# A change to a kernel

A Trainium2 kernel in raw Bass. Each change is traced through the code before it is run; then its result is given, and at the end why.

## The inputs

From the reference program:

~~~python
D_MODEL = 1024
BATCH = 1
SEQ = 256
DEPTH = 2
N_META = 16
N_HEADS = 16
N_KV_HEADS = 4
HEAD_DIM = 64
GROUP = N_HEADS // N_KV_HEADS
WINDOW = 128
BLOCK = 128
ATTN_SCALE = 1.0 / math.sqrt(HEAD_DIM)
Q_DIM = N_HEADS * HEAD_DIM
KV_DIM = N_KV_HEADS * HEAD_DIM
QKV_DIM = Q_DIM + 2 * KV_DIM
NEG_INF = -1e30
NUM_BUCKETS = 32
MAX_EXACT = NUM_BUCKETS // 2
MAX_DISTANCE = 128
RWKV_HEAD = 64
RWKV_HEADS = D_MODEL // RWKV_HEAD
D_DECAY_LORA = 64
D_AAA_LORA = 64
D_GATE_LORA = 160
GN_EPS = 64e-5
D_FF = int(round(8 * D_MODEL / 3 / 256)) * 256
N_EXPERTS = 8
TOP_K = 2
D_FF_EXPERT = 7 * D_MODEL // 2
ALPHA = (2 * DEPTH) ** 0.25
BETA = (8 * DEPTH) ** -0.25
LN_EPS = 1e-5
N_ATTN = (DEPTH + 1) // 2
N_RWKV = DEPTH // 2
kernel_name = "hybrid_swa_sink_rwkv7_moe_deepnorm"
~~~

The reference program's inputs, by name, type and shape:

~~~text
x: float32 [1, 256, 1024]
meta_tokens: float32 [16, 1024]
rel_bias: float32 [32, 16]
ln_mix_g: float32 [2, 1024]
ln_mix_b: float32 [2, 1024]
ln_ffn_g: float32 [2, 1024]
ln_ffn_b: float32 [2, 1024]
attn_w_qkv: float32 [1, 1024, 1536]
attn_b_qkv: float32 [1, 1536]
attn_sinks: float32 [1, 16]
attn_w_o: float32 [1, 1024, 1024]
rwkv_mu: float32 [1, 6, 1024]
rwkv_w0: float32 [1, 1024]
rwkv_w1: float32 [1, 1024, 64]
rwkv_w2: float32 [1, 64, 1024]
rwkv_a0: float32 [1, 1024]
rwkv_a1: float32 [1, 1024, 64]
rwkv_a2: float32 [1, 64, 1024]
rwkv_g1: float32 [1, 1024, 160]
rwkv_g2: float32 [1, 160, 1024]
rwkv_k_k: float32 [1, 1024]
rwkv_k_a: float32 [1, 1024]
rwkv_r_k: float32 [1, 16, 64]
rwkv_w_rkv: float32 [1, 3, 1024, 1024]
rwkv_lnx_g: float32 [1, 1024]
rwkv_lnx_b: float32 [1, 1024]
rwkv_w_o: float32 [1, 1024, 1024]
ffn_w_gu: float32 [1, 1024, 5632]
ffn_w_down: float32 [1, 2816, 1024]
moe_router: float32 [1, 1024, 8]
moe_w_gu: float32 [1, 8, 1024, 7168]
moe_w_down: float32 [1, 8, 3584, 1024]
~~~

## The kernel

This version passes the check below. Parts that the changes do not touch are left out, as marked.

~~~python
from contextlib import ExitStack
import numpy as np
import concourse.bass as bass
from concourse import mybir
from concourse.alu_op_type import AluOpType as ALU
F32, I32 = mybir.dt.float32, mybir.dt.int32
F32R = mybir.dt.float32r
ACT = mybir.ActivationFunctionType
AX = mybir.AxisListType
P = 128
D = 1024
KC = D // P
N_META, SEQ = 16, 256
T = N_META + SEQ
HEADS, KV_HEADS, HD = 16, 4, 64
# ... lines 16 to 18 left out
ALPHA = 4 ** 0.25
LN_EPS, GN_EPS = 1e-5, 64e-5
# ... lines 21 to 27 left out
SL_RKV = SL_DN + FT * KC // TILES
SL_O2 = SL_RKV + 12
# ... lines 30 to 33 left out
KEYS = [[(0, 0, N_META), (1, N_META, 96)], [(0, 0, N_META), (1, N_META, 192)], [(0, 0, N_META), (1, 64, T)]]
# ... lines 35 to 38 left out
V_ROWS = [(2, 0, 0, 0, 16), (2, 16, 0, 64, 64), (2, 80, 1, 0, 48), (3, 0, 1, 48, 80), (3, 80, 4, 0, 16)]
UNITS = [(r // 2, 2 * s + r % 2) for s in range(4) for r in range(6)]
KEPT_K, KEPT_V = 4, 7
# ... lines 42 to 48 stand in the diff
VCOL = {n: KC * i for i, n in enumerate(VECS)}
VCOL["b_k"] = KC * len(VECS)
N_VEC = KC * len(VECS) + 2
ON_SCALAR = ("um", "bk", "xm", "sam", "y")
ON_GPSIMD = ("otm", "ttm0", "ttm")
def recurrence_order():
# ... lines 55 to 57 left out
    for c in range(N_CH):
# ... lines 59 to 66 left out
        parts["sa", c] = halves(["sa"], c), halves(["sam"], c)
        parts["y", c] = halves(["y"], c), halves(["y"], c)
        for i in range(2):
            parts[f"bonus{i}", c] = [("bonus", c, i, 0)], [("bonus", c, i, 0)]
# ... lines 71 to 77 stand in the diff
        if c + 1 < N_CH:
            ahead = [("first", c + 1)] + [("level", c + 1, i) for i in range(len(levels_of(c + 1)))]
        while state or ahead:
            if state:
                order.append(state.pop(0))
# ... lines 83 to 85 left out
    steps = [x for part in order for x in parts[part][1]]
    counts = [{x: n + 1 for n, x in enumerate(y)} for y in
              (pe, [x for x in steps if x[0] not in ON_SCALAR + ON_GPSIMD],
# ... lines 89 to 95 stand in the diff
                                       "root", "k", "kk0", "kk1", "kk2", "a", "kk_e1", "wc", "st"])}
PRE_A = {n: i + 1 for i, n in enumerate(["e1", "em", "square0", "square", "kk", "em_omk", "sqrt"])}
ITEMS = [(x, m) for names, ms in (("wa", (0, 1)), ("g", (0, 1, 2, 3)), ("wa", (2, 3)), ("g", (4, 5, 6, 7)),
                              ("wa", (4, 5, 6, 7))) for m in ms for x in names]
R_BANK = [0, 1, 2, 3, 2, 3, 0, 1]
GROUP = 512
GROUPS = D_FFE // GROUP
SL_GROUP = 4
CAP = 96
# ... lines 105 to 117 left out
MASKS = ["low2", "low2T", "upper_eq", "upper"] + [f"off{b}" for b in LEVELS] + ["eye64"]
def build(nc, A, OUT):
    ctx = ExitStack()
    with ctx:
# ... lines 122 to 127 left out
        with nc.sbuf_tensor("z", [P, KC, T], F32) as z, nc.sbuf_tensor("sq", [P, KC, T], F32) as sq:
            pass
        z_r, sq_r = sb("z_rounded", [P, KC, T], F32R), sb("sq_rounded", [P, KC, T], F32R)
        rstd = sb("rstd", [P, T])
        eye = sb("eye", [P, P])
        ones_d = sb("ones_d", [P, P])
        same_head = sb("same_head", [P, P])
        mean_head = sb("mean_head", [P, P])
        vec = sb("vec", [P, N_VEC])
        wc = sb("wc", [P, KC, N_CH])
        flag = ctx.enter_context(nc.sbuf_tensor("flag", [P, 1], I32))
        with nc.sbuf_tensor("arena", [P, ARENA], F32) as arena, nc.sbuf_tensor("spare", [P, SPARE], F32) as spare:
# ... lines 140 to 145 left out
        PS = ctx.enter_context(nc.psum_tensor("PS", [P, 8, 512], F32))
# ... lines 147 to 155 left out
        masks = carve(0, len(MASKS), CH, memory=spare)
        to_head = carve(len(MASKS) * CH, KC, HEADS, memory=spare)
        from_head = carve(len(MASKS) * CH + KC * HEADS, KC, P, memory=spare)[0:HEADS]
# ... lines 159 to 165 stand in the diff
            return vec[:, VCOL[name]:VCOL[name] + KC].unsqueeze(2).broadcast_to([P, KC, n])
        qx = carve(0, KC, T)
        kx = carve(2176, 2, T + 1)
# ... lines 169 to 171 left out
        bias = carve(4196, HEADS * KN_ALL)
# ... lines 173 to 197 left out
        r_ = carve(0, KC, T)
        k_ = carve(2176, KC, T)
        v_ = carve(4352, KC, T)
        kk = carve(6528, KC, T)
        a_ = carve(8704, KC, T)
        cum = carve(10880, KC, T)
        g_ = carve(13056, KC, T)
        OV = 15232
# ... lines 206 to 211 left out
        mix_hi = [sq_r, rounded("mix_k_hi", 6528, [P, KC, T]), sq_r]
        mix_lo = [rounded("mix_lo", OV, [P, KC, T]), rounded("mix_k_lo", 0, [P, KC, T])]
        mix_lo.append(mix_lo[0])
        omk = carve(1856, KC, memory=spare)
        restart = carve(1856 + KC, 2, T, memory=spare)
        out_hi = rounded("out_hi", 2176, [P, KC, T])
        out_lo = rounded("out_lo", 4352, [P, KC, T])
        e1 = carve(OV + T * KC, KC, T)
# ... lines 220 to 227 left out
        r_kk = arena[:, 0:2 * 6528].rearrange("p (k x) -> p k x", k=2)
# ... lines 229 to 232 left out
        x_hi = sb("x_hi", [P, KC, EXPERTS * CAP], F32R)
        x_lo = sb("x_lo", [P, KC, EXPERTS * CAP], F32R)
# ... lines 235 to 255 left out
        before = next_of(EXPERTS, EXPERTS)
# ... lines 257 to 277 left out
        out_hi_set, out_split = sem("rwkv_out_rounded"), sem("rwkv_out_split")
# ... lines 279 to 310 left out
        r_kept = sem("r_times_decay_kept")
        rk_steps, rk_set = sem("receptance_times_key"), sem("bonus_terms_set")
# ... lines 313 to 315 left out
        c_act, c_pool = sem("chunk_scalar_steps"), sem("chunk_gpsimd_steps")
        gn_dve, gn_act, gn_pe = sem("gn_vector_steps"), sem("gn_scalar_steps"), sem("gn_sums")
# ... lines 318 to 358 left out
        def _(pool):
# ... lines 360 to 362 left out
            pool.dma_start(eye[:, :], A["squares"][:, 0:P]).then_inc(s_early, 16)
# ... lines 364 to 369 left out
            for t, (q0, qn, kn) in enumerate(Q_TILES):
                at = 1
                for s, k0, k1 in KEYS[t]:
                    src = bass.AP(tensor=scratch.tensor, offset=s * LINE + T - q0 - qn + k0,
                                  ap=[[1, qn], [2 * LINE, HEADS], [1, k1 - k0]])
                    pool.dma_start(bias_of(t)[0:qn, :, at:at + k1 - k0], src).then_inc(s_bias[t], 16)
                    at = at + k1 - k0
            pool.wait_ge(qkv_kept, KEPT_V)
            for tile, row, source, first, n in V_ROWS:
                rows = v_tail if source == 4 else vn[:, source, :]
                pool.dma_start(vn[row:row + n, tile, :], rows[first:first + n, :]).then_inc(s_vrows, 16)
            pool.dma_start(ones_d[:, :], A["squares"][:, P:2 * P]).then_inc(s_const, 16)
            pool.dma_start(same_head[:, :], A["squares"][:, 2 * P:3 * P]).then_inc(s_const, 16)
            pool.dma_start(mean_head[:, :], A["squares"][:, 3 * P:4 * P]).then_inc(s_const, 16)
            pool.dma_start(masks[:, :, :], A["masks"]).then_inc(s_const, 16)
            pool.dma_start(to_head[:, :, :], A["to_head"]).then_inc(s_const, 16)
            pool.dma_start(from_head[:, :, :], A["from_head"]).then_inc(s_const, 16)
# ... lines 387 to 401 left out
            pool.dma_start(lora1[:, :, :], A["lora1"]).then_inc(s_lora1, 16)
            pool.dma_start(w2a2, A["lora2"][:, 0, :]).then_inc(s_lora2, 16)
            pool.dma_start(g2[:, :, :], A["lora2"][:, 1:3, :]).then_inc(s_lora2, 16)
            pool.wait_ge(r_kept, 8)
            pool.wait_ge(pre_dve, PRE["st"])
            order, PT, DV, AV, PV = recurrence_order()
            levels_done = []
            for part, c, *level in order:
# ... lines 410 to 413 left out
                if part == "first":
                    for g in range(2):
                        at = (slice(None), slice(4 * g, 4 * g + 4), slice(0, n))
# ... lines 417 to 419 left out
                    for g in range(2):
                        at = (slice(None), slice(4 * g, 4 * g + 4), slice(0, n))
                        pool.wait_ge(c_pool, PV["ttm0", c, 0, g])
                        pool.tensor_tensor(out=ttm[q][at], in0=ttm[q][at], in1=mask("eye64"), op=ALU.add)\
                            .then_inc(c_pool, 1)
                elif part == "level":
                    for g in range(2):
                        at = (slice(None), slice(4 * g, 4 * g + 4), slice(0, n))
                        if len(levels_done) >= 2:
                            pool.wait_ge(c_pe, PT[("u", *levels_done[-2], g)])
# ... lines 430 to 442 stand in the diff
            pool.dma_start(places, A["places"][:, 0:PASSES * CAP + P]).then_inc(s_router, 16)
            pool.dma_start(ones[:, :], A["places"][:, PASSES * CAP + P:]).then_inc(s_router, 16)
        @block.tensor
        def _(pe):
            def products(n, b, width, pieces, tokens_stay=False, before=None):
                def mm(out, w, x, start, stop):
                    return pe.matmul(out, x, w, start=start, stop=stop) if tokens_stay else \
                        pe.matmul(out, w, x, start=start, stop=stop)
                pe.wait_ge(hi_set, n + 1)
                for i, (c, hi, lo, out, start, stop) in enumerate(pieces):
                    if before is not None:
                        before(i)
                    w = w_hi[:, b, width * c:width * (c + 1)]
                    mm(out, w, hi, start, False)
                    last = mm(out, w, lo, False, False)
                last.then_inc(hi_free, 1)
                pe.wait_ge(slab_taken, n + 1)
# ... lines 460 to 466 stand in the diff
                        m, k = tiles[t]
                        if k == 0 and kept is not None and m + before_out >= 8:
# ... lines 469 to 475 stand in the diff
                if l == 3:
                    pe.wait_ge(z_whole, 1)
                for k in range(KC):
                    if l < 3:
                        pe.wait_ge(zsum[l], k + 1)
                    mm = pe.matmul(PS[:, 0, cols], ones_d[:, :], z[:, k, cols], start=k == 0, stop=k == KC - 1)
# ... lines 482 to 536 left out
            def transposes(u):
# ... lines 538 to 542 left out
                for p in range(2):
                    for i, (_, n) in enumerate(parts):
                        at = qn * (len(parts) * p + i)
# ... lines 546 to 617 left out
            for i, (name, m) in enumerate(ITEMS):
                at = slice(P * m, P * (m + 1))
# ... lines 620 to 633 left out
            def head_rows_of_k():
                pe.wait_ge(pre_act, PRE_A["square"])
# ... lines 636 to 639 left out
            def norms_of_k():
                pe.wait_ge(pre_dve, PRE["root"])
                pe.wait_ge(r_kept, 2)
# ... lines 643 to 649 left out
            for i in range(3):
                for n in range(SL_RKV + 4 * i, SL_RKV + 4 * (i + 1)):
                    base = SL_RKV + 4 * i
                    def before(t):
                        m, k = divmod((n - base) * TILES + t, KC)
                        if k == 0:
                            if i == 0:
                                bank_free(len(ITEMS) + m)
                            elif i == 1:
                                pe.wait_ge(rkv_kept, m + 1)
                            elif m < 4:
                                pe.wait_ge(rkv_kept, 8 + m + 1)
                            elif m < 6:
                                pe.wait_ge(r_kept, m - 1)
                            else:
# ... lines 665 to 672 stand in the diff
                        head_rows_of_k()
                    if i == 2 and n == base + 1:
                        norms_of_k()
# ... lines 676 to 692 stand in the diff
                    at = col + CH * (m - 4 * g)
                    for i, (lhsT, rhs) in enumerate(pairs):
                        for p in range(2):
                            mm = pe.matmul(PS[64 * p:64 * p + n_out, b + g, at:at + width],
# ... lines 697 to 703 stand in the diff
                n = tokens_of(c)
# ... lines 705 to 718 stand in the diff
            state = lambda m, p: st[64 * p:64 * p + 64, m, :]
            order, _, DV, AV, PV = recurrence_order()
            def dv(g, name, c, i=0):
                for s, count in ((c_dve, DV), (c_act, AV), (c_pool, PV)):
                    if (name, c, i, g) in count:
                        pe.wait_ge(s, count[name, c, i, g])
            pe.wait_ge(r_kept, 8)
            pe.wait_ge(pre_dve, PRE["st"])
            levels = 0
            for part, c, *level in order:
# ... lines 729 to 735 stand in the diff
                        with_r_kk(a_, c, g, 0)
                    for g in range(2):
                        with_r_kk(k_, c, g, 2)
# ... lines 739 to 745 stand in the diff
                            transposed(g, 2, 0, B, n)
                            transposed(g, 2, 256, K, n).then_inc(c_pe, 1)
                elif part == "level":
# ... lines 749 to 780 left out
                elif part == "y":
                    pairs = [(by_token(sam, c, CH), by_token(mrb[q], c, n)),
                             (by_token(vnat[q], c, CH), by_token(mrk[q], c, n))]
                    if c:
                        pairs.append((state, by_feature(r_, c)))
                    for g in range(2):
                        dv(g, "sam", c)
                        if c < N_CH - 1:
                            dv(g, "bk", c)
# ... lines 790 to 813 stand in the diff
            def tokens_at(t):
                return slice(N_META + P * t, N_META + P * (t + 1))
            for t in range(TT):
# ... lines 817 to 835 left out
            def gather(o):
                pe.wait_ge(hn_split, TT * o + TT)
                for j in range(JOBS):
# ... lines 839 to 841 left out
                    for i, (rows, kept, done) in enumerate(((hn_hi, x_hi_kept, x_hi_ps), (hn_lo, x_lo_kept, x_lo_ps))):
                        if j >= 4:
                            pe.wait_ge(kept, JOBS * o + (j - 3))
# ... lines 845 to 872 left out
            def expert(o, q, e):
# ... lines 874 to 888 left out
                for i in range(SL_EXPERT):
                    g, part = i // SL_GROUP, i % SL_GROUP
                    at = slice(CAP * e, CAP * (e + 1))
# ... lines 892 to 933 left out
        def _(act):
# ... lines 935 to 947 left out
            def layer_norm(l):
                cols = columns_of(l)
# ... lines 950 to 1043 left out
            def round_mix(i, ks):
                for k in ks:
                    act.wait_ge(mixed, 24 + 8 * i + k + 1)
                    act.activation(mix_hi[i][:, k, :], mix[i][:, k, :], ACT.Copy).then_inc(mix_hi_set, 1)
# ... lines 1048 to 1052 left out
            act.activation(hidden[64:128, 0, :], PS[64:128, 4, 0:T], ACT.Copy).then_inc(l1_kept, 1)
            for i, (name, m) in enumerate(ITEMS):
# ... lines 1055 to 1058 left out
                act.activation(out[:, m, :], PS[:, i % 8, 0:T], ACT.Sigmoid, bias=v_of(bias, m)).then_inc(l2_kept, 1)
                if name == "a":
                    round_mix(0, [m])
            for j in range(12):
# ... lines 1063 to 1065 left out
                if j < 8:
                    act.wait_ge(slab_used, n + 1)
                    for m in (2 * j % 8, 2 * j % 8 + 1):
                        act.activation((v_, k_)[j // 4][:, m, :], PS[:, m, 0:T], ACT.Copy).then_inc(rkv_kept, 1)
                if j in (0, 1):
                    round_mix(1, range(4 * j, 4 * j + 4))
                if j == 4:
                    act.wait_ge(pre_dve, PRE["scan1"])
                    act.activation(e1[:, :, :], cum[:, :, :], ACT.Exp, scale=-DECAY).then_inc(pre_act, 1)
                if j in (5, 6):
                    round_mix(2, range(4 * (j - 5), 4 * (j - 5) + 4))
                if j == 5:
                    act.wait_ge(pre_act, PRE_A["e1"])
# ... lines 1079 to 1093 left out
                if j == 8:
                    act.wait_ge(pre_dve, PRE["sums"])
                    act.activation(rstd[0:HEADS, :], rstd[0:HEADS, :], ACT.Sqrt).then_inc(pre_act, 1)
            order, PT, DV, AV, PV = recurrence_order()
            kept = 0
            for part, c, *level in order:
                n, q = tokens_of(c), c % 2
                i = level[0] if level else 0
                at = {"x": 4, "sa": 6, "y": 4, "level": 0, "first": 2}.get(part)
# ... lines 1103 to 1110 stand in the diff
                    rows = PS[:, at + g, 0:256].rearrange("p (m t) -> p m t", m=4)
                    if part == "first":
                        out, rows = bk_nat[q][:, :, heads, :], PS[:, 2 + g, :].rearrange("p (k m t) -> p k m t", k=2, m=4)
# ... lines 1114 to 1120 stand in the diff
                    kept = kept + 1
            assert kept == len(AV)
            act.wait_ge(c_dve, len(DV))
# ... lines 1124 to 1136 stand in the diff
            def round_rows(o):
                for t in range(TT):
                    act.wait_ge(hn_ps, TT * o + (t + 1))
                    act.activation(hn_hi[:, t, :].rearrange("p (b c) -> p b c", b=2), PS[:, 2 * t:2 * t + 2, :],
                                   ACT.Copy).then_inc(hn_hi_set, 1)
            def keep_gathered(o):
                for j in range(JOBS):
                    half, k = divmod(j, KC)
                    act.wait_ge(x_hi_ps, JOBS * o + (j + 1))
                    act.activation(x_hi[:, k, HALF * half:HALF * (half + 1)], PS[:, 2 * (j % 4), 0:HALF],
                                   ACT.Copy).then_inc(x_hi_kept, 1)
            def round_expert_slab(q, i):
# ... lines 1149 to 1152 left out
                act.activation(w_hi[:, n % 2, :], ring[:, n % SLOTS, :], ACT.Copy).then_inc(hi_set, 1)
            def expert(o, q, e):
                for i in range(SL_EXPERT):
# ... lines 1156 to 1165 left out
                    if e == 0 and i == SL_PUT + 2:
                        act.wait_ge(put_ps, o + 1)
                        for c in range(2):
                            act.activation(put[0:CAP, 4 * c:4 * c + 4, :].rearrange("p (b e) t -> p b (e t)", b=2),
                                           PS[0:CAP, 4 + 2 * c:6 + 2 * c, :], ACT.Copy).then_inc(put_kept, 1)
                    if i % SL_GROUP == 3 and 1 <= i // SL_GROUP <= GROUPS:
                        g = i // SL_GROUP - 1
                        act.wait_ge(hidT_ps, GROUPS * q + (g + 1))
                        act.activation(hid_hi[:, 4 * g:4 * g + 4, :].rearrange("p k c -> p (k c)"),
                                       PS[:, 4 + g % 2, 0:4 * CAP], ACT.Copy).then_inc(hid_hi_set, 1)
# ... lines 1176 to 1203 left out
        def _(dve):
            class Steps:
                def __init__(self, s, n=0):
                    self.s, self.n = s, n
                def step(self, ins):
                    self.n = self.n + 1
                    ins.then_inc(self.s, 1)
                    dve.wait_ge(self.s, self.n)
                def mark(self, ins):
                    self.n = self.n + 1
                    ins.then_inc(self.s, 1)
            tt = lambda o, a, b, op=ALU.mult: dve.tensor_tensor(out=o, in0=a, in1=b, op=op)
            def split_slab(n):
                dve.wait_ge(hi_set, n + 1)
                if n >= 2:
                    dve.wait_ge(slab_used, n - 1)
                tt(w_lo[:, n % 2, :], ring[:, n % SLOTS, :], w_hi[:, n % 2, :].bitcast(F32), ALU.subtract)\
                    .then_inc(slab_taken, 1)
# ... lines 1222 to 1234 stand in the diff
            def layer_norm(l):
                s = Steps(ln_dve[l])
                dve.wait_ge(ln_pe[l], 1)
                dve.wait_ge(zsum[l] if l < 3 else z_whole, 8 if l < 3 else 1)
                cols = columns_of(l)
                for k in range(KC):
                    s.mark(dve.tensor_tensor(out=z[:, k, cols], in0=z[:, k, cols], in1=PS[:, 0, cols], op=ALU.subtract))
# ... lines 1242 to 1248 left out
            for i in range(3):
                n = min(512, 2 * LINE - 512 * i)
                dve.wait_ge(s_line_ps, i + 1)
                dve.tensor_copy(line[0:HEADS, 512 * i:512 * i + n], PS[0:HEADS, i, 0:n]).then_inc(s_line, 1)
# ... lines 1253 to 1275 left out
            for t, (q0, qn, kn) in enumerate(Q_TILES):
                dve.tensor_copy(bias_of(t)[0:qn, :, 0:1], sinks[0:qn, :].unsqueeze(2)).then_inc(s_sink_cols, 1)
# ... lines 1278 to 1306 left out
            for f in range(FT):
# ... lines 1308 to 1311 left out
                tt(gu[:, :], sg[:, :], PS[:, 2 * (f % 2), 0:T]).then_inc(dense_gate, 1)
                dve.wait_ge(dense_gate, f + 1)
                tt(dh[:, f % 2, :], gu[:, :], PS[:, 2 * (f % 2) + 1, 0:T]).then_inc(gu_free, 1)
# ... lines 1315 to 1324 left out
            def mixture(out, name, k):
                dve.scalar_tensor_tensor(out=out[:, k, :], in0=z[:, k, :], scalar=v_of(name, k),
                                         in1=h[:, k, :], op0=ALU.mult, op1=ALU.add).then_inc(mixed, 1)
# ... lines 1328 to 1330 left out
            def keep_gate(m):
                i = ITEMS.index(("g", m))
                dve.wait_ge(l2_ps, i + 1)
                dve.tensor_copy(g_[:, m, :], PS[:, i % 8, 0:T]).then_inc(g_kept, 1)
# ... lines 1335 to 1354 left out
            flat = lambda x: x.rearrange("p a b -> p (a b)")
            def pre(name, ins):
                s.step(ins)
# ... lines 1358 to 1368 stand in the diff
                if n + 2 < SL_O2:
                    split_slab(n + 2)
# ... lines 1371 to 1405 left out
                if j == 9:
# ... lines 1407 to 1410 left out
                    s.mark(tt(kk[:, 0:4, :], kk[:, 0:4, :], PS[:, 4:8, 0:T]))
                    s.mark(tt(kk[:, 4:6, :], kk[:, 4:6, :], PS[:, 0:2, 0:T]))
                    parts = kk[:, 6:8, :].rearrange("p m (i t) -> p (m i) t", i=2)
                    pre("kk2", tt(parts, parts, PS[:, 4:8, T:T + T // 2]))
# ... lines 1415 to 1424 stand in the diff
                    keep_r(2 * j - 15)
            dve.wait_ge(r_kept, 8)
            pre("st", dve.memset(st[:, :, :], 0.0))
            order, PT, DV, AV, PV = recurrence_order()
            steps = []
            def step(ins):
                ins.then_inc(c_dve, 1)
                steps.append(ins)
# ... lines 1433 to 1438 left out
            for part, c, *level in order:
# ... lines 1440 to 1444 left out
                def one(g, product, out, a, b=None, op=ALU.mult, width=n):
# ... lines 1446 to 1450 left out
                        dve.wait_ge(c_pe, PT[product, c, i, g])
                    begin()
                    step(dve.tensor_copy(half(out), half(a)) if b is None else tt(half(out), half(a), half(b), op))
                if part == "first":
                    at = MASKS.index("upper_eq")
                    wide = [P, 2, KC // 2, n]
                    for x, out, b in (("b_ra", b_ra[q], 0), ("k_ra", k_ra[q], 2)):
                        for g in range(2):
                            dve.wait_ge(c_pe, PT[x, c, 0, g])
                            begin()
                            step(tt(out[:, :, 4 * g:4 * g + 4, 0:n],
                                    PS[:, b + g, :].rearrange("p (m k t) -> p k m t", k=2, m=4)[:, :, :, 0:n],
                                    masks[:, at:at + 2, 0:n].unsqueeze(2).broadcast_to(wide)))
                    both("l_v", tm[q], 0, mask("low2", n))
                    both(None, tm[q], tm[q], mask("eye64", n), ALU.add)
                    for g in range(2):
                        begin()
                        step(dve.tensor_copy(vnat[q][:, 4 * g:4 * g + 4, :],
                                             PS[:, g, 256:512].rearrange("p (m t) -> p m t", m=4)))
                elif part == "level":
                    kinds = slice(0, 2) if i < len(levels_of(c)) - 1 else slice(1, 2)
                    for g in range(2):
                        dve.wait_ge(c_pe, PT["tut", c, i, g])
                        begin()
                        t = t_both[q][:, kinds, 4 * g:4 * g + 4, 0:n]
                        step(tt(t, t, PS[:, 2 + g, :].rearrange("p (k m t) -> p k m t", k=2, m=4)[:, kinds, :, 0:n],
                                ALU.add))
                elif part[:-1] == "bonus":
# ... lines 1479 to 1516 stand in the diff
                dve.wait_ge(hi_set, SL_EXPERT * q + (n + 1))
                dve.wait_ge(slab_used, SL_EXPERT * q + (n - 1))
                tt(w_lo[:, n % 2, :], ring[:, n % SLOTS, :], w_hi[:, n % 2, :].bitcast(F32), ALU.subtract)\
# ... lines 1520 to 1540 left out
            def split_rows(o):
                for t in range(TT):
                    dve.wait_ge(hn_hi_set, TT * o + (t + 1))
                    two_banks = lambda x: x.rearrange("p (b c) -> p b c", b=2)
                    tt(two_banks(hn_lo[:, t, :]), PS[:, 2 * t:2 * t + 2, :], two_banks(hn_hi[:, t, :]).bitcast(F32),
                       ALU.subtract).then_inc(hn_split, 1)
            def build_picks(first):
                four = [P, TT, EXPERTS // 2, CAP]
                for half in range(2):
                    at = slice(4 * half, 4 * half + 4)
                    tt(pick[:, :, at, :], first.unsqueeze(1).unsqueeze(1).broadcast_to(four),
                       place[:, :, at].unsqueeze(3).broadcast_to(four), ALU.is_equal).then_inc(picked, 1)
# ... lines 1553 to 1575 left out
            def keep_slot_gates(o):
                dve.wait_ge(slots_ps, o + 1)
                at = 2 * EXPERTS + 1
                dve.tensor_copy(slot_gate[0:CAP, :], PS[0:CAP, 4, 0:at * EXPERTS - EXPERTS:at]).then_inc(pads, 1)
# ... lines 1580 to 1582 left out
            def split_out(q, e):
                for i in range(2):
                    at = slice(GROUP * i, GROUP * (i + 1))
# ... lines 1586 to 1589 left out
            def add_out(q, part):
                dve.wait_ge(scattered, 2 * q + (part + 1))
                for i in range(2):
                    m = 4 * part + 2 * i
                    at = z[:, m:m + 2, N_META:T]
# ... lines 1595 to 1658 left out
def constants():
# ... lines 1660 to 1675 left out
    masks = np.stack([np.concatenate([m[n], m[n]], 0) for n in MASKS], 1).astype(np.float32)
    before = np.broadcast_to((np.arange(8)[None, :] < np.arange(8)[:, None]).astype(np.float32), (P, 8, 8))
# ... lines 1678 to 1681 left out
    to_head = np.zeros((P, KC, HEADS), np.float32)
    from_head = np.zeros((HEADS, KC, P), np.float32)
# ... lines 1684 to 1731 left out
    A = {n[3:]: nc.dram_tensor(n, a.shape, F32, kind="ExternalInput").ap() for n, a in arrays.items()}
# ... lines 1733 to 1736 left out
~~~

## The check

Each version is built for the chip and then run in the instruction-level simulator with its race detector on. The run must end, and the outputs must be finite and agree with the reference within bounds. A version can fail by a data race, a semaphore race, a deadlock, NaN or inf, wrong values, a read of memory that it has not written, or a refusal by the build. The simulator fills memory that was never written with NaN and refuses most reads of bytes that still belong to an earlier tile.

## Change 1, to the kernel above

~~~diff
--- before.py
+++ after.py
@@ -42,7 +42,9 @@
 Q_MAX = 96
 LINE = 2 * T - 1
 CH = 64
-N_CH = -(-T // CH)
+N_CH = 1 + SEQ // CH
+START = [0] + [N_META + CH * i for i in range(SEQ // CH)]
+TEXT = slice(N_META, T)
 LEVELS = [2, 4, 8, 16, 32]
 VECS = ["g0", "b0", "g1", "b1", "g2", "b2", "g3", "b3", "mu_r", "mu_k", "mu_v", "mu_w", "mu_a", "mu_g",
         "w0", "a0", "k_k", "k_a", "r_k", "lnx_g", "lnx_b", "b_q"]
@@ -71,7 +73,7 @@
         parts["s", c] = halves(["s"], c), halves(["st0", "st"], c)
     order = [("first", 0)] + [("level", 0, i) for i in range(len(levels_of(0)))]
     for c in range(N_CH):
-        state = [("x", c), ("sa", c), ("y", c)] + ([("s", c)] if c < N_CH - 1 else [])
+        state = [("x", c), ("sa", c)] + ([("y", c)] if c else []) + ([("s", c)] if c < N_CH - 1 else [])
         if c == N_CH - 1:
             state[1:1], state[3:3] = [("bonus0", c)], [("bonus1", c)]
         ahead = []
@@ -89,7 +91,7 @@
                [x for x in steps if x[0] in ON_SCALAR], [x for x in steps if x[0] in ON_GPSIMD])]
     return order, *counts
 def tokens_of(c):
-    return min(CH, T - CH * c)
+    return CH if c else N_META
 def levels_of(c):
     return [b for b in LEVELS if b < tokens_of(c)]
 PRE = {n: i + 1 for i, n in enumerate(["omk", "restart", "starts", "scan0", "scan1", "a_em", "sums", "k_em",
@@ -159,7 +161,7 @@
         def quarter(x, i):
             return x[:, GROUP * i:GROUP * (i + 1)]
         def columns_of(l):
-            return slice(N_META if l == 3 else 0, T)
+            return slice(N_META if l > 1 else 0, T)
         def v_of(name, m):
             return vec[:, VCOL[name] + m:VCOL[name] + m + 1]
         def v_all(name, n=T):
@@ -430,13 +432,11 @@
                         pool.tensor_tensor(out=otm[len(levels_done) % 2][at], in0=ltm[q][at],
                                            in1=mask(f"off{LEVELS[level[0]]}"), op=ALU.mult).then_inc(c_pool, 1)
                     levels_done.append((c, level[0]))
-                elif part == "x" and c == 0:
-                    for i in range(N_CH):
-                        at = (slice(None), slice(None), slice(CH * i, CH * i + tokens_of(i)))
-                        pool.tensor_tensor(out=z[at], in0=r_[at], in1=k_[at], op=ALU.mult).then_inc(rk_steps, 1)
-                        pool.wait_ge(rk_steps, i + 1)
-                        pool.tensor_tensor(out=z[at], in0=z[at], in1=v_all("r_k", tokens_of(i)), op=ALU.mult)\
-                            .then_inc(rk_set, 1)
+                elif part == "x" and c:
+                    at = (slice(None), slice(None), slice(START[c], START[c] + n))
+                    pool.tensor_tensor(out=z[at], in0=r_[at], in1=k_[at], op=ALU.mult).then_inc(rk_steps, 1)
+                    pool.wait_ge(rk_steps, c)
+                    pool.tensor_tensor(out=z[at], in0=z[at], in1=v_all("r_k", n), op=ALU.mult).then_inc(rk_set, 1)
             pool.wait_ge(slab_used, SL_MOE)
             pool.dma_start(router[:, :, :], A["router"]).then_inc(s_router, 16)
             pool.dma_start(before[:, :, :], A["before"]).then_inc(s_router, 16)
@@ -460,7 +460,7 @@
                 for c, hi, lo, out, start, stop in pieces:
                     last = mm(out, w_lo[:, b, width * c:width * (c + 1)], hi, False, stop)
                 last.then_inc(slab_used, 1)
-            def linear(base, outs, chunks, x_hi, x_lo, ready, kept=None, before_out=0):
+            def linear(base, outs, chunks, x_hi, x_lo, ready, kept=None, before_out=0, cols=slice(0, T)):
                 for n in range(base, base + outs * chunks // TILES):
                     tiles = [divmod((n - base) * TILES + t, chunks) for t in range(TILES)]
                     def before(t):
@@ -469,7 +469,7 @@
                             pe.wait_ge(kept, m + before_out - 7)
                         if m == 0:
                             pe.wait_ge(ready[0], ready[1](k))
-                    products(n, n % 2, P, [(t, x_hi(k), x_lo(k), PS[:, m, 0:T], k == 0, k == chunks - 1)
+                    products(n, n % 2, P, [(t, x_hi(k), x_lo(k), PS[:, m, cols], k == 0, k == chunks - 1)
                                            for t, (m, k) in enumerate(tiles)], before=before)
             def layer_norm(l):
                 cols = columns_of(l)
@@ -665,8 +665,9 @@
                                 pe.wait_ge(pre_dve, PRE["kk1"])
                         if m == 0:
                             pe.wait_ge(mix_split, 8 * i + k + 1)
-                    products(n, n % 2, P, [(t, mix_hi[i][:, k, :], mix_lo[i][:, k, :],
-                                            PS[:, R_BANK[m] if i == 2 else m, 0:T], k == 0, k == KC - 1)
+                    cols = TEXT if i == 2 else slice(0, T)
+                    products(n, n % 2, P, [(t, mix_hi[i][:, k, cols], mix_lo[i][:, k, cols],
+                                            PS[:, R_BANK[m] if i == 2 else m, cols], k == 0, k == KC - 1)
                                            for t in range(TILES) for m, k in [divmod((n - base) * TILES + t, KC)]],
                              before=before)
                     if i == 2 and n == base:
@@ -676,17 +677,17 @@
             def head_sums(square, x, wait, value, done):
                 pe.wait_ge(wait, value)
                 for m in range(KC):
-                    mm = pe.matmul(PS[:, m, 0:T], square, x(m), start=True, stop=True)
+                    mm = pe.matmul(PS[:, m, TEXT], square, x(m), start=True, stop=True)
                 mm.then_inc(done, 1)
             def head_rows(wait, value, done):
                 pe.wait_ge(wait, value)
                 for m in range(KC):
-                    mm = pe.matmul(PS[0:HEADS, 0, 0:T], to_head[:, m, :], sq[:, m, :], start=m == 0, stop=m == KC - 1)
+                    mm = pe.matmul(PS[0:HEADS, 0, TEXT], to_head[:, m, :], sq[:, m, TEXT], start=m == 0, stop=m == KC - 1)
                 mm.then_inc(done, 1)
             def rows_to_features(wait, value, done):
                 pe.wait_ge(wait, value)
                 for m in range(KC):
-                    mm = pe.matmul(PS[:, m, 0:T], from_head[:, m, :], rstd[0:HEADS, :], start=True, stop=True)
+                    mm = pe.matmul(PS[:, m, TEXT], from_head[:, m, :], rstd[0:HEADS, TEXT], start=True, stop=True)
                 mm.then_inc(done, 1)
             def per_head(g, b, n_out, width, *pairs, col=0):
                 for m in range(4 * g, 4 * g + 4):
@@ -697,7 +698,9 @@
                                            lhsT(m, p), rhs(m, p), start=i == 0, stop=i == len(pairs) - 1)
                 mm.then_inc(c_pe, 1)
             def by_feature(x, c):
-                return lambda m, p: x[64 * p:64 * p + 64, m, CH * c:CH * c + tokens_of(c)]
+                return lambda m, p: x[64 * p:64 * p + 64, m, START[c]:START[c] + tokens_of(c)]
+            def rows_of(x, c):
+                return lambda m, p: x[64 * p:64 * p + 64, m, START[c]:START[c] + CH]
             def by_token(x, c, width):
                 return lambda m, p: x[64 * p:64 * p + tokens_of(c), m, 0:width]
             def with_r_kk(x, c, g, b):
@@ -705,14 +708,14 @@
                 for m in range(4 * g, 4 * g + 4):
                     out = PS[:, b + g, 2 * CH * (m % 4):2 * CH * (m % 4 + 1)].rearrange("p (k t) -> p k t", k=2)
                     for p in range(2):
-                        mm = pe.matmul(out[64 * p:64 * p + n, :, 0:n], by_feature(x, c)(m, p),
-                                       r_kk[64 * p:64 * p + 64, :, T * m + CH * c:T * m + CH * c + n],
+                        mm = pe.matmul(out[64 * p:64 * p + CH, :, 0:n], rows_of(x, c)(m, p),
+                                       r_kk[64 * p:64 * p + 64, :, T * m + START[c]:T * m + START[c] + n],
                                        start=True, stop=True)
                 mm.then_inc(c_pe, 1)
             def transposed(g, b, col, x, n):
                 for m in range(4 * g, 4 * g + 4):
                     for p in range(2):
-                        mm = pe.matmul(PS[64 * p:64 * p + n, b + g, col + CH * (m % 4):col + CH * (m % 4 + 1)],
+                        mm = pe.matmul(PS[64 * p:64 * p + CH, b + g, col + CH * (m % 4):col + CH * (m % 4 + 1)],
                                        x(m, p), masks[64 * p:64 * p + 64, MASKS.index("eye64"), :],
                                        start=True, stop=True)
                 return mm
@@ -729,7 +732,7 @@
                 n, q = tokens_of(c), c % 2
                 last = len(levels_of(c)) - 1
                 if part == "first":
-                    A, B, K, V = (by_feature(x, c) for x in (kk, a_, k_, v_))
+                    A, B, K, V = (rows_of(x, c) for x in (kk, a_, k_, v_))
                     for g in range(2):
                         if c:
                             dv(g, "t+", c - 1, len(levels_of(c - 1)) - 1)
@@ -739,7 +742,7 @@
                     for g in range(2):
                         dv(g, "b_ra", c)
                         transposed(g, 0, 256, V, n)
-                        per_head(g, 0, n, n, (A, B))
+                        per_head(g, 0, CH, n, (A, by_feature(a_, c)))
                     if c < N_CH - 1:
                         for g in range(2):
                             dv(g, "k_ra", c)
@@ -790,24 +793,25 @@
                         per_head(g, 4, 64, n, *pairs)
                 elif part[:-1] == "bonus":
                     i = int(part[-1])
-                    pe.wait_ge(rk_set, N_CH)
+                    pe.wait_ge(rk_set, N_CH - 1)
                     for g in range(2):
                         if i:
                             dv(0, "bonus", c, 0)
                         else:
                             dv(g, "t+", c, last)
                     for m in range(4):
-                        mm = pe.matmul(PS[:, m, 0:T], same_head[:, :], z[:, 4 * i + m, :], start=True, stop=True)
+                        mm = pe.matmul(PS[:, m, TEXT], same_head[:, :], z[:, 4 * i + m, TEXT], start=True, stop=True)
                     mm.then_inc(c_pe, 1)
                 else:
                     for g in range(2):
                         per_head(g, 6, 64, CH, (by_token(bnat[q], c, CH), by_token(sam, c, CH)),
                                  (by_token(knat[q], c, CH), by_token(vnat[q], c, CH)))
             pe.wait_ge(c_dve, len(DV))
-            head_sums(mean_head[:, :], lambda m: r_[:, m, :], c_act, len(AV), gn_pe)
+            head_sums(mean_head[:, :], lambda m: r_[:, m, TEXT], c_act, len(AV), gn_pe)
             head_rows(gn_act, 1, gn_pe)
             rows_to_features(gn_dve, 3, gn_pe)
-            linear(SL_O2, 8, KC, lambda k: out_hi[:, k, :], lambda k: out_lo[:, k, :], (out_split, lambda k: k + 1))
+            linear(SL_O2, 8, KC, lambda k: out_hi[:, k, TEXT], lambda k: out_lo[:, k, TEXT], (out_split, lambda k: k + 1),
+                   cols=TEXT)
             layer_norm(2)
             pe.wait_ge(ln_act[2], LN_READY + 7)
             pe.wait_ge(s_router, 64)
@@ -1103,8 +1107,9 @@
                 name = {"x": "x", "sa": "sa", "y": "y", "level": "u", "first": "bk"}.get(part)
                 if at is None or part == "first" and c == N_CH - 1:
                     continue
+                start = START[c]
                 if part == "y":
-                    act.wait_ge(rk_set, c + 1)
+                    act.wait_ge(rk_set, c)
                 for g in range(2):
                     heads = slice(4 * g, 4 * g + 4)
                     act.wait_ge(c_pe, PT[name, c, i, g])
@@ -1114,7 +1119,7 @@
                     elif part == "level":
                         out, rows = um[:, heads, 0:n], rows[:, :, 0:n]
                     elif part == "y":
-                        out, rows = r_[:, heads, CH * c:CH * c + n], rows[:, :, 0:n]
+                        out, rows = r_[:, heads, start:start + n], rows[:, :, 0:n]
                     else:
                         out = (xm if part == "x" else sam)[:, heads, :]
                     act.activation(out, rows, ACT.Copy).then_inc(c_act, 1)
@@ -1124,13 +1129,13 @@
             act.wait_ge(c_pe, len(PT))
             round_slab(SL_O2)
             act.wait_ge(gn_dve, 1)
-            act.activation(sq[:, :, :], r_[:, :, 0:T], ACT.Square).then_inc(gn_act, 1)
+            act.activation(sq[:, :, TEXT], r_[:, :, TEXT], ACT.Square).then_inc(gn_act, 1)
             act.wait_ge(gn_dve, 2)
-            act.activation(rstd[0:HEADS, :], rstd[0:HEADS, :], ACT.Sqrt).then_inc(gn_act, 1)
+            act.activation(rstd[0:HEADS, TEXT], rstd[0:HEADS, TEXT], ACT.Sqrt).then_inc(gn_act, 1)
             round_slab(SL_O2 + 1)
             for k in range(KC):
                 act.wait_ge(gn_dve, GN_OUT + 3 * (k + 1))
-                act.activation(out_hi[:, k, :], r_[:, k, 0:T], ACT.Copy).then_inc(out_hi_set, 1)
+                act.activation(out_hi[:, k, TEXT], r_[:, k, TEXT], ACT.Copy).then_inc(out_hi_set, 1)
             for n in range(SL_O2 + 2, SL_MOE):
                 round_slab(n)
             layer_norm(2)
@@ -1222,13 +1227,13 @@
             def left(lo, x, hi, wait, value, done):
                 dve.wait_ge(wait, value)
                 tt(lo, x, hi.bitcast(F32), ALU.subtract).then_inc(done, 1)
-            def residual(l, base, chunks):
+            def residual(l, base, chunks, cols=slice(0, T)):
                 slabs = KC * chunks // TILES
                 for n in range(slabs):
                     dve.wait_ge(slab_used, base + n + 1)
                     for m in range(KC):
                         if (chunks * (m + 1) - 1) // TILES == n:
-                            dve.scalar_tensor_tensor(out=z[:, m, :], in0=h[:, m, :], scalar=ALPHA, in1=PS[:, m, 0:T],
+                            dve.scalar_tensor_tensor(out=z[:, m, cols], in0=h[:, m, cols], scalar=ALPHA, in1=PS[:, m, cols],
                                                      op0=ALU.mult, op1=ALU.add).then_inc(zsum[l], 1)
                     if base + n + 2 < SL_MOE:
                         split_slab(base + n + 2)
@@ -1358,11 +1363,12 @@
                 assert s.n == PRE[name], name
             def keep_r(m):
                 dve.wait_ge(pre_act, PRE_A["e1"])
-                tt(r_[:, m, :], PS[:, R_BANK[m], 0:T], e1[:, m, :]).then_inc(r_kept, 1)
+                dve.memset(r_[:, m, 0:N_META], 0.0)
+                tt(r_[:, m, TEXT], PS[:, R_BANK[m], TEXT], e1[:, m, TEXT]).then_inc(r_kept, 1)
             pre("omk", dve.tensor_scalar(omk, vec[:, VCOL["k_a"]:VCOL["k_a"] + KC], -1.0, 1.0, ALU.mult, ALU.add))
             pre("restart", dve.memset(restart[:, :, :], 1.0))
             for c in range(N_CH):
-                i = dve.memset(restart[:, :, CH * c:CH * c + 1], 0.0)
+                i = dve.memset(restart[:, :, START[c]:START[c] + 1], 0.0)
             pre("starts", i)
             for j in range(12):
                 n = SL_RKV + j
@@ -1415,10 +1421,10 @@
                     pre("a", dve.scalar_tensor_tensor(out=a_[:, :, :], in0=a_[:, :, :], scalar=-1.0, in1=kk[:, :, :],
                                                       op0=ALU.mult, op1=ALU.mult))
                     for c in range(N_CH):
-                        t = CH * c + tokens_of(c)
-                        i = tt(kk[:, :, CH * c + 1:t], kk[:, :, CH * c + 1:t], e1[:, :, CH * c:t - 1])
+                        t = START[c] + tokens_of(c)
+                        i = tt(kk[:, :, START[c] + 1:t], kk[:, :, START[c] + 1:t], e1[:, :, START[c]:t - 1])
                     pre("kk_e1", i)
-                    pre("wc", dve.tensor_copy(wc[:, :, 0:N_CH - 1], e1[:, :, CH - 1:CH * (N_CH - 1):CH]))
+                    pre("wc", dve.tensor_copy(wc[:, :, 0:N_CH - 1], e1[:, :, N_META - 1:START[N_CH - 1]:CH]))
                 if j > 9:
                     dve.wait_ge(slab_used, n + 1)
                     keep_r(2 * j - 16)
@@ -1479,38 +1485,38 @@
                     i = int(part[-1])
                     dve.wait_ge(c_pe, PT["bonus", c, i, 0])
                     begin()
-                    step(tt(z[:, 4 * i:4 * i + 4, :], PS[:, 0:4, 0:T], v_[:, 4 * i:4 * i + 4, :]))
+                    step(tt(z[:, 4 * i:4 * i + 4, TEXT], PS[:, 0:4, TEXT], v_[:, 4 * i:4 * i + 4, TEXT]))
                 elif part == "s":
                     both("s", st, st, 6, ALU.add, width=CH)
                     both(None, st, st, wc[:, :, c:c + 1].broadcast_to([P, KC, CH]), width=CH)
             assert len(steps) == len(DV)
             dve.wait_ge(c_dve, len(DV))
             s = Steps(gn_dve)
-            y = r_[:, :, :]
+            y = r_[:, :, TEXT]
             dve.wait_ge(c_pe, len(PT))
             split_slab(SL_O2)
             dve.wait_ge(gn_pe, 1)
-            s.step(tt(y, y, PS[:, :, 0:T], ALU.subtract))
+            s.step(tt(y, y, PS[:, :, TEXT], ALU.subtract))
             dve.wait_ge(gn_pe, 2)
-            s.mark(dve.tensor_scalar(rstd[0:HEADS, :], PS[0:HEADS, 0, 0:T], 1.0 / HD, GN_EPS, ALU.mult, ALU.add))
+            s.mark(dve.tensor_scalar(rstd[0:HEADS, TEXT], PS[0:HEADS, 0, TEXT], 1.0 / HD, GN_EPS, ALU.mult, ALU.add))
             dve.wait_ge(gn_act, 2)
-            s.step(dve.reciprocal(rstd[0:HEADS, :], rstd[0:HEADS, :]))
+            s.step(dve.reciprocal(rstd[0:HEADS, TEXT], rstd[0:HEADS, TEXT]))
             split_slab(SL_O2 + 1)
             dve.wait_ge(gn_pe, 3)
             assert s.n == GN_OUT
             for k in range(KC):
-                yk = r_[:, k, 0:T]
-                s.step(dve.scalar_tensor_tensor(out=yk, in0=yk, scalar=v_of("lnx_g", k), in1=PS[:, k, 0:T],
+                yk = r_[:, k, TEXT]
+                s.step(dve.scalar_tensor_tensor(out=yk, in0=yk, scalar=v_of("lnx_g", k), in1=PS[:, k, TEXT],
                                                 op0=ALU.mult, op1=ALU.mult))
-                s.step(dve.scalar_tensor_tensor(out=yk, in0=yk, scalar=v_of("lnx_b", k), in1=z[:, k, :],
+                s.step(dve.scalar_tensor_tensor(out=yk, in0=yk, scalar=v_of("lnx_b", k), in1=z[:, k, TEXT],
                                                 op0=ALU.add, op1=ALU.add))
-                s.mark(tt(yk, yk, g_[:, k, :]))
+                s.mark(tt(yk, yk, g_[:, k, TEXT]))
                 if k:
                     dve.wait_ge(gn_dve, s.n - 3)
-                    left(out_lo[:, k - 1, :], r_[:, k - 1, 0:T], out_hi[:, k - 1, :], out_hi_set, k, out_split)
+                    left(out_lo[:, k - 1, TEXT], r_[:, k - 1, TEXT], out_hi[:, k - 1, TEXT], out_hi_set, k, out_split)
             dve.wait_ge(gn_dve, s.n)
-            left(out_lo[:, KC - 1, :], r_[:, KC - 1, 0:T], out_hi[:, KC - 1, :], out_hi_set, KC, out_split)
-            residual(2, SL_O2, KC)
+            left(out_lo[:, KC - 1, TEXT], r_[:, KC - 1, TEXT], out_hi[:, KC - 1, TEXT], out_hi_set, KC, out_split)
+            residual(2, SL_O2, KC, TEXT)
             layer_norm(2)
             def split_expert_slab(q, i):
                 n = SL_MOE + i
~~~

### Trace

1. The hunks, in order.
 - `N_CH = 1 + SEQ // CH` = 5 (it was ceil(272/64) = 5). `START` = [0, 16, 80, 144, 208], `TEXT` = 16:272.
 - `order`: part `("y", 0)` is dropped. `tokens_of`: 16, 64, 64, 64, 64. `columns_of(2)` becomes 16:272.
 - Pool: the products into `z` move from one burst at `x, 0` to one chunk per `x, c` for c = 1..4; `rk_steps` and `rk_set` now end at 4.
 - PE: `linear` gains `cols`; the receptance products, group-norm sums, bonus and output projection use `TEXT`.
 - PE: new `rows_of` reads 64 columns, and `with_r_kk`, `transposed` and `l_v` write 64 rows.
 - PE: the bonus waits `rk_set` 4. ACT: `y` waits `rk_set` c and writes at `START[c]`; group-norm steps use `TEXT`.
 - DVE: `residual` gains `cols`; `keep_r` gains a memset; `restart`, `kk_e1` and `wc` use the new boundaries; group norm uses `TEXT`.

2. Do the boundaries tile T? 0:16, 16:80, 80:144, 144:208, 208:272: yes. `wc` reads `e1[:, :, 15:208:64]` = columns 15, 79, 143, 207, four elements for `0:N_CH - 1`, each the last token of chunks 0..3. `kk_e1` at c=0 multiplies `kk` 1:16 by `e1` 0:15, at c=4 `kk` 209:272 by `e1` 208:271. `restart` is zeroed at each start. The decay products agree with the new chunks, and the longest chunk is still 64, so the exponent range does not grow.

3. Is the memset in `keep_r` safe? `r_` at arena 0 overlaps `mix_k_lo`, which PE reads for the keys. The memset stands right before the multiply that always wrote all 272 columns of that row, behind the same waits, so its hazards are a subset of the old ones. Readers of columns 0:16 wait `r_kept` 8. The memset carries no increment; the following multiply on the same in-order engine does, and the two write disjoint columns with no read between. `pre("starts", i)` uses the same form, incrementing on the last of several memsets. Those values only feed chunk 0's receptance columns, which nobody uses once `y, 0` is gone.

4. Chunk 0 now has 16 tokens and comes first. Do 128-partition readers meet unwritten PSUM? `with_r_kk` writes `out[64 * p:64 * p + CH, :, 0:n]`, 64 rows in each half, and `b_ra`/`k_ra` read exactly 0:n of each block. `transposed` writes 64 rows by 64 columns: columns 256:512 of banks 0 and 1 for `vnat`, all 512 of banks 2 and 3 for `bk_nat`. `l_v` writes 64 rows by 16 columns. The rows beyond token 16 hold other tokens' finite numbers; `rows_of(x, 0)` is 0:64, all written before `PRE["st"]`.

5. What of the other readers at c=0? ACT reads banks 4 to 7, columns 0:256, for `xm` and `sam`. The key products wrote 0:272 of all eight banks on all 128 partitions, so unwritten rows of the small product are stale but finite. `tut` adds from banks 2 and 3, columns 0:16 of each 64, covered by step 4. `um` reads banks 0 and 1, 0:16 per head, covered by `l_v`. Spare rows of `tm`, `xm`, `sam` are excluded by `by_token`, which takes `64 * p:64 * p + tokens_of(c)`. No NaN arises, and three levels of additions on finite junk cannot overflow.

6. Operand shapes. `with_r_kk`: lhsT 64x64, rhs [64, 2, n], out [64, 2, n]; starting partitions 0 and 64. `rows_of(x, 4)` is 208:272, in bounds. `l_v` has lhsT `A` 64x64 and rhs 64 by n, out width n. The F32R products are 256 wide inside one bank. All legal.

7. Removing `("y", 0)` removes its PE waits. Listed: `dv(g, "sam", c)` and `if c < N_CH - 1: dv(g, "bk", c)`. The `else` branch for `s` is printed whole and has no wait. It reads `sam`, `bnat`, `knat`, `vnat` and overwrites banks 6 and 7, which ACT reads to make `sam`. Does `s, 0` race with ACT?

8. The order decides. `while state or ahead` pops one state part, then lines 83 to 85 are left out; they must hold the taking of `ahead` parts and the definition of `pe`. With one part per turn the order is x0, first1, sa0, level(1,0), s0. A level on PE forms `u`, ACT copies it to `um`, and `tut` needs `um`, so PE must wait `c_act` at the count of `um, 1, 0`. `c_act` counts ACT steps in order, and both halves of `sam, 0` precede that `um`. Reaching it means `sam, 0` is written and banks 6 and 7 have been read. Two parts per turn gives level(1,1), level(1,2) between, with the same effect. If the left-out lines put no level part between `sa, 0` and `s, 0`, the hole would open; ahead has six parts against three state parts.

9. The other operands of `s, 0`: `bk, 0` is an earlier `c_act` count than `sam, 0`. `vnat` of chunk 0 is an earlier DVE step than the last `t+` of chunk 0, which PE awaits in `first, 1`. Both close.

10. Does anything else look up `y, 0`? The `dv` helper tests `if (name, c, i, g) in count`, so a missing key gives no wait. `x, 1` then overwrites bank 4, whose last reader is `xm, 0`; `sa, 0` consumed `xm`, so PE has already passed it. A direct `PT["y", ...]` lookup for another chunk is not printed; ACT's uses only its own part. `kept == len(AV)` stays consistent because both come from `order`.

11. `rk_set`: Pool at `x, c` makes `rk_steps` = c, waits c, then raises `rk_set` to c. ACT overwrites `r_` of chunk c only after `rk_set` c; PE's bonus waits 4. Pool reaches `x, c` after only earlier parts, whose waits are on DVE, PE and Pool steps of those or still earlier parts: no cycle. `z` columns written are 16:272, and bonus reads `TEXT`. Nothing printed reads `z` between.

12. Tail: `sq`, `rstd`, `out_hi`, `out_lo` are written and read at `TEXT`; `residual(2, ..., TEXT)` writes `z` at `TEXT` and `layer_norm(2)` uses 16:272, the form already in use for l = 3. The rest gathers from `N_META` on, so meta columns are not needed. Values hold, as in this layer meta tokens affect the text only through `st` and the token shift, which the change leaves alone.

13. Forecast: a pass. The riskiest new access is `s, 0` reading `sam` without its own wait; the `um` wait of chunk 1's level between `sa, 0` and `s, 0` closes it, resting on the interleave in `while state or ahead`. A data race there is the remaining alternative.

Verdict before the run: it passes the check (chance of passing: 77 in 100).

### Result

The version passed the check. It also gave the right result on a Trainium2 chip.

## Why change 1 passed

A near version read memory that it had not written, or went out of bounds:

~~~text
RuntimeError: Attempt to read data for psum tensor PS (id: 1) accessed memory that's partially uninitialized
~~~

From that version to this one:

~~~diff
--- before.py
+++ after.py
@@ -700,13 +700,15 @@
             def by_feature(x, c):
                 return lambda m, p: x[64 * p:64 * p + 64, m, START[c]:START[c] + tokens_of(c)]
+            def rows_of(x, c):
+                return lambda m, p: x[64 * p:64 * p + 64, m, START[c]:START[c] + CH]
             def by_token(x, c, width):
                 return lambda m, p: x[64 * p:64 * p + tokens_of(c), m, 0:width]
             def with_r_kk(x, c, g, b):
-                n, kinds = tokens_of(c), slice(0 if c else 1, 2)
+                n = tokens_of(c)
                 for m in range(4 * g, 4 * g + 4):
                     out = PS[:, b + g, 2 * CH * (m % 4):2 * CH * (m % 4 + 1)].rearrange("p (k t) -> p k t", k=2)
                     for p in range(2):
-                        mm = pe.matmul(out[64 * p:64 * p + n, kinds, 0:n], by_feature(x, c)(m, p),
-                                       r_kk[64 * p:64 * p + 64, kinds, T * m + START[c]:T * m + START[c] + n],
+                        mm = pe.matmul(out[64 * p:64 * p + CH, :, 0:n], rows_of(x, c)(m, p),
+                                       r_kk[64 * p:64 * p + 64, :, T * m + START[c]:T * m + START[c] + n],
                                        start=True, stop=True)
                 mm.then_inc(c_pe, 1)
@@ -714,5 +716,5 @@
                 for m in range(4 * g, 4 * g + 4):
                     for p in range(2):
-                        mm = pe.matmul(PS[64 * p:64 * p + n, b + g, col + CH * (m % 4):col + CH * (m % 4 + 1)],
+                        mm = pe.matmul(PS[64 * p:64 * p + CH, b + g, col + CH * (m % 4):col + CH * (m % 4 + 1)],
                                        x(m, p), masks[64 * p:64 * p + 64, MASKS.index("eye64"), :],
                                        start=True, stop=True)
@@ -731,5 +733,5 @@
                 last = len(levels_of(c)) - 1
                 if part == "first":
-                    A, B, K, V = (by_feature(x, c) for x in (kk, a_, k_, v_))
+                    A, B, K, V = (rows_of(x, c) for x in (kk, a_, k_, v_))
                     for g in range(2):
                         if c:
@@ -741,5 +743,5 @@
                         dv(g, "b_ra", c)
                         transposed(g, 0, 256, V, n)
-                        per_head(g, 0, n, n, (A, B))
+                        per_head(g, 0, CH, n, (A, by_feature(a_, c)))
                     if c < N_CH - 1:
                         for g in range(2):
@@ -1362,4 +1364,5 @@
             def keep_r(m):
                 dve.wait_ge(pre_act, PRE_A["e1"])
+                dve.memset(r_[:, m, 0:N_META], 0.0)
                 tt(r_[:, m, TEXT], PS[:, R_BANK[m], TEXT], e1[:, m, TEXT]).then_inc(r_kept, 1)
             pre("omk", dve.tensor_scalar(omk, vec[:, VCOL["k_a"]:VCOL["k_a"] + KC], -1.0, 1.0, ALU.mult, ALU.add))
@@ -1457,13 +1460,12 @@
                 if part == "first":
                     at = MASKS.index("upper_eq")
-                    kinds = slice(0 if c else 1, 2)
-                    wide = [P, 2 if c else 1, KC // 2, n]
+                    wide = [P, 2, KC // 2, n]
                     for x, out, b in (("b_ra", b_ra[q], 0), ("k_ra", k_ra[q], 2)):
                         for g in range(2):
                             dve.wait_ge(c_pe, PT[x, c, 0, g])
                             begin()
-                            step(tt(out[:, kinds, 4 * g:4 * g + 4, 0:n],
-                                    PS[:, b + g, :].rearrange("p (m k t) -> p k m t", k=2, m=4)[:, kinds, :, 0:n],
-                                    masks[:, at:at + 2, 0:n][:, kinds, :].unsqueeze(2).broadcast_to(wide)))
+                            step(tt(out[:, :, 4 * g:4 * g + 4, 0:n],
+                                    PS[:, b + g, :].rearrange("p (m k t) -> p k m t", k=2, m=4)[:, :, :, 0:n],
+                                    masks[:, at:at + 2, 0:n].unsqueeze(2).broadcast_to(wide)))
                     both("l_v", tm[q], 0, mask("low2", n))
                     both(None, tm[q], tm[q], mask("eye64", n), ALU.add)
~~~

The weak place is chunk 0, now 16 tokens, run first and read by full-height instructions. VectorE takes all 128 partitions in `step(tt(out[:, :, 4 * g:4 * g + 4, 0:n],`. The write that satisfies it is `out[64 * p:64 * p + CH, :, 0:n]` with `rows_of(x, c)(m, p)`: 64 rows in each half.

The near version wrote `out[64 * p:64 * p + n, kinds, 0:n]`, rows 0:16 and 64:80 only, yet its multiply kept every partition, as did the copies of transposed data. Earlier key products covered columns 0:272; for the third and fourth `m` of a group (each `m` is a pair of heads) its reads start at columns 320 and 448. No printed line fills those on rows 16:64 and 80:128 of banks 0 to 3. The message, "psum tensor PS ... partially uninitialized", fits. It names no instruction; the first `b_ra` of chunk 0 is the likely reader.

The deciding rule, that a read may not include unwritten PSUM, comes from the message. `transposed` and `per_head(g, 0, CH, n, ...)` gained the same rows. Writing both kinds also makes PE read `r_` columns 0:16, which the new memset fills with zeros. The old first chunk had 64 tokens, so `n` itself covered the rows. The spare rows stay harmless because `by_token` stops at `tokens_of(c)`.

The trace in hindsight. The forecast was right. Step 4 decided it: 64 rows per half in `with_r_kk`, `transposed` and `l_v`, exactly the rows the near version lacked. 
Recounted: `wc` takes columns 15, 79, 143, 207; `ahead` has six parts against three of `state`; chunk 0 has three levels.
Step 8 rested on left-out lines, both the interleave and the waits inside a level. Steps 5 and 10 also leaned on unprinted readers and writers. The clean run with the race detector settles the doubt about `s, 0` reading `sam` once the waits of `y, 0` are gone, for this schedule in the simulator; the correct chip result agrees but does not prove an order.

To carry over. When a change makes the first chunk shorter, compare the rows each matmul writes to PSUM with the partitions its VectorE or ScalarE reader takes. Earlier full-height writes protect only the columns they covered.
